# A change to a kernel

A Trainium2 kernel in raw Bass. Each change is traced through the code before it is run; then its result is given, and at the end why.

## The inputs

From the reference program:

~~~python
D_MODEL = 1024
BATCH = 1
SEQ = 512
DEPTH = 1
GRID_W = 64
CTX_LEN = 256
N_HEADS = 16
Q_RANK = 256
KV_RANK = 128
NOPE_DIM = 64
ROPE_DIM = 32
V_DIM = 64
ROPE_THETA = 10000.0
Q_BLOCK = 128
ATTN_SCALE = (NOPE_DIM + ROPE_DIM) ** -0.5
CONV_CH = D_MODEL
CONV_WIDTH = 31
CONV_HALF = CONV_WIDTH // 2
P_HEADS = 8
N_KEYS = 128
N_EXPERTS = N_KEYS * N_KEYS
P_DK = 256
P_TOPK = 16
P_CHUNK = 128
EPS = 1e-6
OFF_Q = 0
OFF_KV = Q_RANK
OFF_CONV = Q_RANK + KV_RANK + ROPE_DIM
OFF_GATE = OFF_CONV + 2 * CONV_CH
N_IN = OFF_GATE + 2 * D_MODEL
DEPTH_2 = 2
N_MIXERS = 2
N_A = (DEPTH_2 + 1) // 2
N_B = DEPTH_2 // 2
A_HEADS = 16
A_QK_DIM = 64
A_V_DIM = 64
A_KV_RANK = 256
IDX_HEADS = 8
IDX_DIM = 64
TOPK_MAX = 256
A_SPLITS = [A_HEADS * A_QK_DIM,
            A_HEADS * A_QK_DIM + A_KV_RANK,
            A_HEADS * A_QK_DIM + A_KV_RANK + IDX_HEADS * IDX_DIM,
            A_HEADS * A_QK_DIM + A_KV_RANK + IDX_HEADS * IDX_DIM + IDX_DIM]
A_IN = A_SPLITS[-1] + IDX_HEADS
def setup_inputs(seed=0):
    out = dict(first_inputs(seed))
    for name, value in second_inputs(seed + 1).items():
        if name != "x":
            out[name + "_2"] = value
    return out
def setup_inputs(seed=0):
    import zlib
    import numpy as np
    out = dict(_drawn_inputs(seed))
    spreads = {}
    factors = {'ctx': 3.555,
     'norm1_g': 5.769,
     'q_norm_g': 8.0,
     'kv_norm_g': 8.0,
     'conv_b': 6.969,
     'conv_ln_g': 5.741,
     'conv_ln_b': 8.0,
     'ada_b_2': 3.517,
     'a_kv_norm_2': 8.0,
     'b_subln_2': 8.0}
    for name, (base, spread) in spreads.items():
        noise = np.random.default_rng([zlib.crc32(name.encode()), seed]).standard_normal(out[name].shape)
        drawn = base * np.exp(spread * noise) if base else spread * noise
        out[name] = __import__('jax').numpy.asarray(drawn.astype(out[name].dtype))
    for name, factor in factors.items():
        out[name] = (out[name] * factor).astype(out[name].dtype)
    return out
~~~

## The kernel

This version passes the check below. Parts that the changes do not touch are left out, as marked.

~~~python
from contextlib import ExitStack
import numpy as np
import concourse.bass as bass
from concourse import mybir
F32 = mybir.dt.float32
F32R = mybir.dt.float32r
U32 = mybir.dt.uint32
ACT = mybir.ActivationFunctionType
ALU = mybir.AluOpType
AX = mybir.AxisListType
P = 128
D = 1024
KC = D // P
T = 512
TC = 256
TB = T // P
KEYS = T + TC
HEADS = 16
PAIRS = HEADS // 2
NOPE, ROPE, VD = 64, 32, 64
QK = NOPE + ROPE
# ... lines 22 to 28 stand in the diff
GB = ND // 32
GI = ND // 64
NORM_TILES = 78
IDX_H = 8
SEL = 128
FF = 4096
EPS1, EPS2 = 1e-6, 1e-5
NEG = -1e30
LOWEST = -3.0e38
TAKEN = -1.0e38
SCALE1 = float(QK) ** -0.5
SCALE2 = 64.0 ** -0.5
IW_SCALE = float(IDX_H) ** -0.5 * 64.0 ** -0.5
ALPHA = 4.0 ** 0.25
LAM_INIT = 0.8 - 0.6 * float(np.exp(-0.3))
BUCKETS = 32
GRID_W = 64
RING = 4
AHEAD = 3
BLOCKS = 8 * PAIRS
EARLY_CONV = 5 * (CONV_W + 1)
R_IN = 0
R_CONV = 1
R_GATE = R_CONV + 4
R_MLA = R_GATE + 4
R_WO = R_MLA + 2
R_PW = R_WO + 2
R_OUT = R_PW + 2
R_PQ = R_OUT + 2
# ... lines 58 to 64 stand in the diff
R_MLP1 = R_AWO + 2
R_DIFF = R_MLP1 + 16
R_BWO = R_DIFF + 6
# ... lines 68 to 78 stand in the diff
MLA_MODS = 32
_cols = {}
_at = 0
for _name, _n in [("c", 8 * 4), ("b_mod", 48), ("ada_b", 96), ("norm1_g", 8), ("norm2_g", 8),
                  ("q_norm_g", 2), ("kv_norm_g", 1), ("conv_w", 8 * CONV_W), ("conv_b", 8),
                  ("conv_ln_g", 8), ("conv_ln_b", 8), ("final_g", 8), ("ln_g", 32), ("ln_b", 32),
                  ("a_kv_norm", 2), ("b_subln", 1)]:
    _cols[_name] = _at
    _at += _n
PACK = _at
BIAS_Z = 640
def build(nc, w_all, w_mods, w_modr, c_rows, x_t, ctx_t, pack, trig, trig_q, sub_keys, rel_bias, bias_hot, b_lambda, w_uv, out):
    gates_dram = nc.dram_tensor("gates_scratch", [16, P, T], F32).ap()
    peer_gate_dram = nc.dram_tensor("peer_gate_scratch", [GB, P, P * 32], F32).ap()
    act_dram = nc.dram_tensor("act_scratch", [CHUNK_ROUNDS, P, RING, ND], F32).ap()
    bias_row_dram = nc.dram_tensor("bias_row_scratch", [HEADS, P, BIAS_Z], F32)
    bias_rows = bias_row_dram.ap()
    with ExitStack() as ctx:
        def sem(name):
            return ctx.enter_context(nc.semaphore(name))
        base = (nc.sbuf_base + 127) // 128 * 128
        def at(kb, name, shape, dt=F32):
            return nc.alloc_sbuf_tensor_at(name, shape, dt, offset=base + int(kb * 1024))
        raw = [at(4 * j, f"raw{j}", [P, 8, P]) for j in range(RING)]
        w_hi = [at(16 + 4 * j, f"w_hi{j}", [P, 8, P], F32R) for j in range(RING)]
        w_lo = [at(32 + 4 * j, f"w_lo{j}", [P, 8, P], F32R) for j in range(RING)]
        mod_in = [at(48 + 4 * j, f"mod_in{j}", [P, D]) for j in range(2)]
        mod_up = [at(kb, f"mod_up{q}", [P, 2, MOD_UP * P]) for q, kb in enumerate((72, 88, 125.5 + 17, 125.5 + 63))]
        X = at(56, "X", [P, KC, T])
        RH = at(72, "RH", [P, KC, T], F32R)
        RL = at(88, "RL", [P, KC, T], F32R)
        sq = [at(104 + 2 * j, f"sq{j}", [P, T]) for j in range(2)]
        root = at(108, "root", [P, T])
        rinv = at(110, "rinv", [P, T])
        t_sb = [at(112 + 2 * j, f"t_sb{j}", [P, T]) for j in range(2)]
        f_sb = [at(116 + 2 * j, f"f_sb{j}", [P, T]) for j in range(2)]
        pk = at(120, "pk", [P, PACK])
        ident = at(122.5, "ident", [P, P])
        ones = at(123, "ones", [P, P])
        MOD = at(123.5, "MOD", [P, MOD_UP, 2])
# ... lines 119 to 123 left out
        psum_row = at(124.5, "psum_row", [P, 4])
# ... lines 125 to 128 left out
        S = 125.5
        ypad = at(S, "ypad", [P, KC, T + 2 * HALF_W])
        KT = [[at(S + kb + 3 * m, f"KT{x}_{m}", [P, KEYS]) for m in range(2)] for x, kb in enumerate((17, 70))]
# ... lines 132 to 136 left out
        CX = at(S + 39, "CX", [P, KC, TC])
        CH = at(S + 47, "CH", [P, KC, TC], F32R)
        CL = at(S + 55, "CL", [P, KC, TC], F32R)
        cqT = at(S + 63, "cqT", [P, 2, T])
        ckvT = at(S + 67, "ckvT", [P, KEYS])
        sig = [at(S + 70 + 2 * j, f"sig{j}", [P, T]) for j in range(2)]
        QT = [[at(kb + 2 * m, f"QT{x}_{m}", [P, T]) for m in range(2)] for x, kb in enumerate((S + 39, 107))]
        VT = at(S + 43, "VT", [P, KEYS])
        Vk = [at(kb, f"Vk{x}", [P, 6, P]) for x, kb in enumerate((S + 46, 104))]
        trig2 = at(S + 80, "trig2", [P, T])
        mrow = at(S + 47, "mrow", [P, T])
        cvec = at(118, "cvec", [P, 8, 32])
        rinvc = at(S + 79, "rinvc", [P, TC])
        Pm = [at(S + kb, f"Pm{j}", [P, KEYS]) for j, kb in enumerate((49, 52, 67))]
        PT = at(S + 55, "PT", [P, 6, T])
        Mg = at(S + 17, "Mg", [P, KC, T])
        gate_sb = at(S + 33, "gate_sb", [P, KC, T])
        VH = at(S + 49, "VH", [P, KC, T], F32R)
        VL = at(S + 65, "VL", [P, KC, T], F32R)
        SK = at(S, "SK", [P, 16, P])
        qs = [at(S + 8 + 2 * j, f"qs{j}", [P, T]) for j in range(2)]
        left = at(S + 12, "left", [P, TB, NK])
        cand = at(S + 14, "cand", [P, TB, 256])
        cand2 = at(S + 18, "cand2", [P, TB, 256])
        hit = at(S + 22, "hit", [P, TB, 256])
        top_v = [at(S + 26 + m / 4, f"top_v{m}", [P, TB, TOPK]) for m in range(2)]
        top_i = [at(S + 26.5 + m / 4, f"top_i{m}", [P, TB, TOPK], U32) for m in range(2)]
        top_f = [at(S + 27 + m / 4, f"top_f{m}", [P, TB, TOPK]) for m in range(2)]
        best = at(S + 27.5, "best", [P, TB, TOPK])
        best_i = at(S + 27.75, "best_i", [P, TB, TOPK], U32)
        half_i = [at(S + 28 + m / 4, f"half_i{m}", [P, TB, TOPK], U32) for m in range(2)]
        half_f = [at(S + 28.5 + m / 4, f"half_f{m}", [P, TB, TOPK]) for m in range(2)]
        zsum = at(S + 29, "zsum", [P, TB * PEER_H])
        zmax = at(S + 29.25, "zmax", [P, TB * PEER_H])
        E = [at(S + 76 + 2 * m, f"E{m}", [P, TB, PEER_H, TOPK]) for m in range(3)]
        crow = at(S + 76, "crow", [P, D])
        sc_sb = [at(S + 32 + 2 * g, f"sc_sb{g}", [P, TB, NK]) for g in range(16)]
        act_out = [at(104 + 2 * c, f"act_out{c}", [P, ND]) for c in range(RING)]
        Gs = [at(S + 16 * j, f"Gs{j}", [P, P, 32]) for j in range(2)]
# ... lines 176 to 193 stand in the diff
        KVH = at(S, "KVH", [P, 2, T], F32R)
        KVL = at(S + 4, "KVL", [P, 2, T], F32R)
        M = [None] + [at(S + 8 + 2 * b, f"M{b + 1}", [P, T], F32R) for b in range(3)]
        ident_r = at(104, "ident_r", [P, P], F32R)
        kvT = at(S + 14, "kvT", [P, 2, T])
        iqT = at(S + 18, "iqT", [P, 4, T])
        ikT = at(S + 26, "ikT", [P, T])
        iwT = at(S + 28, "iwT", [P, T])
        IW = at(S + 30, "IW", [P, TB, IDX_H])
        top8 = at(S + 30.25, "top8", [P, 4, 8])
        score = [None] + [at(S + 31 + 2 * b, f"score{b + 1}", [P, T]) for b in range(3)]
        hotz = at(S + 38, "hotz", [BUCKETS + 1, BIAS_Z])
        relb = at(S + 40.5, "relb", [BUCKETS + 1, HEADS])
        lb_sb = at(S + 34, "lb_sb", [P, 256])
        brow = at(S + 41, "brow", [HEADS, BIAS_Z])
        Tb = [at(S + 14 + 2 * j, f"Tb{j}", [P, T]) for j in range(4)]
        Qa = at(S + 46, "Qa", [P, PAIRS, T])
        Ka = at(S + 62, "Ka", [P, PAIRS, T])
        Va = [at(kb, f"Va{p}", [P, TB, P]) for p, kb in
              enumerate((S + 22, S + 24, S + 28, 106, 112, 114, 116, 118))]
        q2 = [at(kb, f"q2_{j}", [P, T]) for j, kb in enumerate((S + 22, 106))]
        k2 = [at(kb, f"k2_{j}", [P, T]) for j, kb in enumerate((S + 24, 114))]
        vT2 = at(S + 26, "vT2", [P, T])
        v2 = [at(kb, f"v2_{j}", [P, TB, P]) for j, kb in enumerate((S + 28, 118))]
        ss = [at(S + 30 + 2 * j, f"ss{j}", [P, T]) for j in range(2)]
        P2 = [at(S + kb, f"P2_{j}", [P, T]) for j, kb in enumerate((34, 36, 78, 80))]
        E2 = P2 + ss
        PT2 = [at(kb, f"PT2_{j}", [P, TB, T]) for j, kb in enumerate((S + 38, 48))]
        OH = at(S + 46, "OH", [P, KC, T], F32R)
        OL = at(S + 62, "OL", [P, KC, T], F32R)
        HH = at(S, "HH", [P, 16, T], F32R)
        HL = at(S + 32, "HL", [P, 16, T], F32R)
        Y2 = at(S + 64, "Y2", [P, KC, T])
        ps = ctx.enter_context(nc.psum_tensor("ps", [P, 8, T], F32))
        psf = ps[:].rearrange("p b t -> p (b t)")
        def bank(b, n=T):
            return psf[:, b * T:b * T + n]
        def col(name, k=0, n=1):
            c = _cols[name] + k
# ... lines 233 to 268 left out
        act_saved = [sem(f"act_saved{x}") for x in range(2)]
# ... lines 270 to 311 left out
        def product(slot, weight_tiles, out_ap, rhs_pairs, start=True, stop=True):
            last = None
            n = len(weight_tiles)
            for x, (k, (rh, rl)) in enumerate(zip(weight_tiles, rhs_pairs)):
# ... lines 316 to 365 left out
        def dve_total(dve, tl, total, w):
            for k in range(1, KC):
                dve.wait_ge(sq_done, tl["sq"] + k + 1)
                nc.vector.tensor_tensor(total[:, 0:w], sq[0][:, 0:w] if k == 1 else total[:, 0:w],
                                        sq[k % 2][:, 0:w], ALU.add).then_inc(sq_used, 1)
# ... lines 371 to 434 left out
        def dve_centre(dve, tl, src, b=5):
            tl["mean"] += 1
            dve.wait_ge(sums_done, tl["mean"])
            nc.vector.tensor_scalar(rinv[:], bank(b), 1.0 / D, None, ALU.mult)
# ... lines 439 to 461 left out
        def _(sp):
# ... lines 463 to 484 left out
            sp.dma_start(crow[:], bass.AP(c_rows.tensor, 0, [[0, P], [1, D]])).then_inc(crow_in, 16)
# ... lines 486 to 492 left out
            with sp.Fori(R_MLA + 4, R_UV) as r:
                for j in range(RING):
                    weights(r, j)
            for j in range(RING):
                weights(R_UV, j)
            for x in range(2):
                modulation(MLA_MODS + x, x)
            for u in range(3):
                weights(R_UV + 1, u)
            with sp.Fori(0, LATE) as i:
                for c in range(RING):
                    weights(i + (R_UV + 1 + (c + 3) // RING), (c + 3) % RING)
                    modulation(i * 4 + (MLA_MODS + 2 + c), c % 2)
            with sp.Fori(0, MOD_ROUNDS) as q:
                weights(q + (R_D + 1), 3)
                modulation(q * 2 + (MLA_MODS + 4 * LATE + 2), 0)
                weights(q + (R_D + 2), 0)
                weights(q + (R_D + 2), 1)
                modulation(q * 2 + (MLA_MODS + 4 * LATE + 3), 1)
                weights(q + (R_D + 2), 2)
            weights(R_D + MOD_ROUNDS + 1, 3)
            with sp.Fori(R_D + MOD_ROUNDS + 2, R_DSA_IN) as r:
                for j in range(RING):
                    weights(r, j)
            for u in range(3 * RING + 1):
                weights(R_DSA_IN + u // RING, u % RING)
                if u >= 7:
                    modulation(MODX_N - 13 + u, (u - 7) % 2)
            for j in range(1, RING):
                weights(R_DSA_IN + 3, j)
            with sp.Fori(R_DSA_IN + 4, ROUNDS + 1) as r:
                for j in range(RING):
                    weights(r, j)
            for k in range(KC):
                sp.wait_ge(norm_f, NORM_TILES - KC + k + 1)
                sp.dma_start(out[:, k, :], X[:, k, :]).then_inc(out_done, 16)
            sp.wait_ge(out_done, 16 * KC)
        @block.gpsimd
        def _(pool):
            g = nc.gpsimd
            g.memset(cvec[:], 0.0).then_inc(cvec_zero, 1)
            g.memset(ones[:], 1.0)
            g.memset(ident[:], 0.0)
            g.memset(eps[:, 0:1], EPS1)
            g.memset(eps[:, 1:2], EPS2)
            g.memset(ypad[:], 0.0)
            g.iota(iota[:], pattern=[[1, P]], base=0, channel_multiplier=0,
                   allow_small_or_imprecise_dtypes=True).then_inc(iota_made, 1)
            pool.drain()
            g.affine_select(out=ident[:], in_=ident[:], compare_op=ALU.not_equal, fill=1.0, base=0,
                            pattern=[[-1, P]], channel_multiplier=1).then_inc(consts_made, 1)
            with pool.Fori(0, GI) as i:
                for b in range(2):
                    pool.wait_ge(g_evac, 16 * i + 8 * b + 8)
                    pool.dma_start(peer_gate_dram[i * 2 + b],
                                   Gs[b][:].rearrange("p e t -> p (e t)")).then_inc(g_out[b], 16)
# ... lines 549 to 557 stand in the diff
                                     bass.IndirectOffsetOnAxis(ap=pair_i[:, n:n + 1], axis=0)).then_inc(uv_in[n % 3], 16)
            gd = peer_gate_dram.rearrange("b p (r x) -> p b r x", x=P)
            for n in range(2):
                gather(n)
            for q in range(CHUNK_ROUNDS + 1):
                if q < CHUNK_ROUNDS:
                    if q >= 2:
                        pool.wait_ge(w_done, RING * (q - 1))
                    pool.dma_start(GL[q % 2][:], gd[:, :, q, :]).then_inc(gl_in[q % 2], 16)
                    for x in range(2):
                        pool.wait_ge(act_saved[x], 32 * (q + 1))
                    pool.dma_start(act_in[q % 2][:], act_dram[q]).then_inc(act_back[q % 2], 16)
                for n in range(max(PER * (q - 1) + 2, 2), min(PER * q + 2, NS)):
                    gather(n)
            for b in range(1, TB):
                pool.wait_ge(ix_scored, b)
                blk = score[b][:, b * P:(b + 1) * P]
                g.affine_select(out=blk, in_=blk, compare_op=ALU.is_ge, fill=LOWEST, base=0,
                                pattern=[[-1, P]], channel_multiplier=1).then_inc(ix_masked, 1)
            pool.wait_ge(bias_out, 16)
            for a in range(2):
                if a:
                    pool.wait_ge(unit_done, RING * R_DIFF)
                for p in range(PAIRS):
                    for m in range(2):
                        if p >= 2:
                            pool.wait_ge(att[a]["mx"], 8 * (p - 1))
                        src = bass.AP(bias_row_dram, (2 * p + m) * P * BIAS_Z + P - 1,
                                      [[BIAS_Z - 1, P], [1, T]])
                        pool.dma_start(Tb[2 * (p % 2) + m][:], src).then_inc(
                            bias_in[2 * (p % 2) + m], 16)
        def act_root_table(act):
            nc.scalar.activation(lam[:, 6:7], eps[:, 0:1], ACT.Sqrt)
        def act_residual_norm(act, tl, r0, layer, which):
            act_root_table(act)
            for n in range(8):
                hi_ahead(act, r0 + n // 4, n % 4)
            act_post(act, tl, layer, which)
        def act_post(act, tl, layer, which):
            act_squares(act, tl, xk, KC, T, act_centred(act, tl))
# ... lines 598 to 632 left out
        def act_selected(act):
            sc, A = nc.scalar, att[0]
            def exponential(u, m):
                w, x, c = (u % TB + 1) * P, 2 * u + m, (2 * u + m) % 4
                act.wait_ge(A["mx"], x + 1)
                sc.activation(E2[x % 6][:, 0:w], E2[x % 6][:, 0:w], ACT.Exp, bias=nmax[:, c:c + 1], scale=-1.0,
                              accum_out=psum_row[:, c:c + 1]).then_inc(A["ex"], 1)
# ... lines 640 to 662 left out
        def act_diff(act):
# ... lines 664 to 680 left out
            def exponentials(u):
                w, c = (u % TB + 1) * P, 2 * u % 4
                for m in range(2):
                    e = E2[(2 * u + m) % 6][:, 0:w]
                    act.wait_ge(A["mx"], 2 * u + m + 1)
                    sc.activation(e, e, ACT.Exp, bias=nmax[:, c + m:c + m + 1], scale=-1.0,
                                  accum_out=psum_row[:, c + m:c + m + 1]).then_inc(A["ex"], 1)
# ... lines 688 to 762 left out
        def _(act):
# ... lines 764 to 795 left out
            for n, (lo, w) in enumerate(((0, T), (T, TC))):
# ... lines 797 to 856 left out
            def exponential(t):
# ... lines 858 to 860 left out
                sc.activation(Pm[t % 3][:], bank(2 * (t % 2), KEYS), ACT.Exp, bias=nmax[:, t % 2:t % 2 + 1],
                              accum_out=psum_row[:, t % 2:t % 2 + 1]).then_inc(exp_done, 1)
# ... lines 863 to 945 left out
            def act_early(r, n, c, split=True):
# ... lines 947 to 949 left out
                act.wait_ge(act_saved[c % 2], 32 * n + 16 * (c // 2))
                sc.activation(act_out[c][:], bank(c, ND), ACT.Gelu).then_inc(up_free, 1)
                act.wait_ge(up_free, RING * n + c + 1 + RING)
                act.dma_start(act_dram[n, :, c, :], act_out[c][:]).then_inc(act_saved[c % 2], 16)
# ... lines 954 to 976 left out
            act.dma_start(crow2[:], bass.AP(c_rows.tensor, D, [[0, P], [1, D]])).then_inc(crow_in, 16)
# ... lines 978 to 995 left out
            with act.Fori(0, LATE - 1) as i:
                for c in range(RING):
                    act_early(i + R_UV, i + EARLY, c)
            def act_w(q, par, c):
                act.wait_ge(w_done, RING * q + c + 1)
                sc.activation(WH[par][:, c, :], wf[c % 2][:], ACT.Copy).then_inc(wh_done, 1)
            def pair_weight(n):
                act.wait_ge(dot_done, n + 1)
                sc.activation(pair_a[:, n % 4:n % 4 + 1], pair_s[:, n:n + 1], ACT.Gelu).then_inc(pair_ready, 1)
                act.wait_ge(pair_ready, 2 * n + 1)
                sc.activation(pair_w[:, n:n + 1], pair_a[:, n % 4:n % 4 + 1], ACT.Copy,
                              scale=pair_g[:, n:n + 1]).then_inc(pair_ready, 1)
            def act_down(q, par, more=True):
                for c in range(RING):
                    hi_ahead(act, q + R_D, c)
# ... lines 1011 to 1013 left out
                    if more and c in DOT_AT:
                        pair_weight(PER * (q + 1) + DOT_AT.index(c))
            for c in range(RING):
                act_early(R_D - 1, CHUNK_ROUNDS - 1, c)
                act_w(0, 0, c)
                if c in DOT_AT:
                    pair_weight(DOT_AT.index(c))
            for q in range(CHUNK_ROUNDS - 1):
                act_down(q, q % 2)
            act_root_table(act)
            act_down(CHUNK_ROUNDS - 1, 1, False)
            for n, k in enumerate(LAST_ORDER):
# ... lines 1026 to 1076 left out
        def dve_retrieve(dve, tl):
# ... lines 1078 to 1080 left out
            def pick(g, r, k0, k1, breaks):
# ... lines 1082 to 1109 left out
                for b in range(TB):
                    v.tensor_tensor(cand[:, b, :].rearrange("p (x y) -> p x y", x=TOPK),
                                    top_v[0][:, b, :].unsqueeze(2).to_broadcast([P, TOPK, TOPK]),
                                    top_v[1][:, b, :].unsqueeze(1).to_broadcast([P, TOPK, TOPK]), ALU.add)
# ... lines 1114 to 1139 left out
                for x in range(2):
                    for b in range(TB):
                        v.tensor_tensor(hit[:, b, :].rearrange("p (x y) -> p x y", x=TOPK),
                                        half_f[x][:, b, :].unsqueeze(2).to_broadcast([P, TOPK, TOPK]),
                                        io16, ALU.is_equal)
                    dve.drain()
                    splits(9 + 3 * x)
                    for b in range(TB):
                        hb = hit[:, b, :].rearrange("p (x y) -> p x y", x=TOPK)
                        v.tensor_tensor(hb, hb, top_f[x][:, b, :].unsqueeze(1).to_broadcast([P, TOPK, TOPK]),
                                        ALU.mult)
                    dve.drain()
                    splits(10 + 3 * x)
                    v.tensor_reduce(E[x][:, :, h, :], hit[:].rearrange("p b (x y) -> p b x y", x=TOPK),
                                    AX.X, ALU.add)
                    dve.drain()
                    splits(11 + 3 * x)
            for j in range(RING):
                lo_ahead(dve, R_PQ, j)
            for i in range(1, 4):
                for j, (k0, k1, breaks) in enumerate(((0, 1, 3), (1, 6, 15), (6, 7, 3), (7, 12, 15))):
                    pick(RING * i - RING + j, R_PQ + 3 * i - 2, k0, k1, breaks)
            for j, (k0, k1, breaks) in enumerate(((0, 1, 3), (1, 8, 15), (8, 9, 3), (9, 16, 15))):
                pick(12 + j, R_UP, k0, k1, breaks)
            bv = E[2][:].rearrange("p b h k -> p (b h) k")
            v.tensor_copy(zmax[:], bv[:, :, 0])
            dve.drain()
            v.tensor_tensor(bv, bv, zmax[:].unsqueeze(2).to_broadcast([P, TB * PEER_H, TOPK]), ALU.subtract)
            dve.drain().then_inc(z_ready, 1)
            dve.wait_ge(z_exp, 1)
            v.tensor_reduce(zsum[:], bv, AX.X, ALU.add)
            dve.drain()
            v.reciprocal(zsum[:], zsum[:])
            dve.drain()
            v.tensor_tensor(bv, bv, zsum[:].unsqueeze(2).to_broadcast([P, TB * PEER_H, TOPK]), ALU.mult)
            for c in range(2):
                lo_ahead(dve, R_UP + 4, c)
            dve.drain()
            for x in range(PARTS):
                tok, rows = slice(P - NS, P), slice(NS * x, NS * x + NS)
                hs = slice(PEER_H // PARTS * x, PEER_H // PARTS * (x + 1))
# ... lines 1181 to 1187 stand in the diff
        def dve_residual_norm(dve, tl, r0, layer, which):
            v = nc.vector
            g0 = 48 * layer + 16
            v.tensor_scalar(gain[:, :, 1], MOD2[:, g0:g0 + 8], 1.0, None, ALU.add)
            dve.drain()
            for n in range(8):
                lo_ahead(dve, r0 + n // 4, n % 4)
                dve.wait_ge(unit_done, RING * r0 + n + 1)
                v.scalar_tensor_tensor(X[:, n, :], bank(n % 4), gain[:, n, 1:2], X[:, n, :], ALU.mult,
                                       ALU.add).then_inc(x_made, 1)
            dve.drain()
            dve_post(dve, tl, layer, which)
        def dve_post(dve, tl, layer, which):
            v = nc.vector
            last = (layer, which) == (1, 1)
            c = (layer * 2 + which) * 8
            if not last:
                s0 = 48 * layer + 24 if which == 0 else 48
                g = gain[:, :, 0]
                v.tensor_scalar(g, MOD2[:, s0 + 8:s0 + 16], 1.0, None, ALU.add)
                dve.drain()
                v.tensor_tensor(shift[:], g, col("ln_b", c, 8), ALU.mult)
                dve.drain()
                v.tensor_tensor(g, g, col("ln_g", c, 8), ALU.mult)
                v.tensor_tensor(shift[:], shift[:], MOD2[:, s0:s0 + 8], ALU.add)
                dve.drain()
            dve_centre(dve, tl, xk, 5 if which == 0 else 0)
            dve_rinv(dve, tl, T)
            if last:
                dve_scaled(dve, tl, xk, KC, T)
            else:
                dve_scaled(dve, tl, xk, KC, T, rhk, rlk)
                for k in range(KC):
                    v.scalar_tensor_tensor(X[:, k, :], X[:, k, :], col("ln_g", c + k), rinv[:],
                                           ALU.mult, ALU.mult)
                dve.drain()
                for k in range(KC):
                    v.tensor_scalar(X[:, k, :], X[:, k, :], col("ln_b", c + k), ALPHA, ALU.add, ALU.mult)
        def bias_block(dve, a, p, m, b):
            if b == 0:
                dve.wait_ge(bias_in[2 * (p % 2) + m], 64 * a + 16 * (p // 2) + 16)
            return Tb[2 * (p % 2) + m][:, (TB - 1 - b) * P:TB * P]
        def dve_selected(dve):
            v, A = nc.vector, att[0]
            def biased(u, m):
# ... lines 1233 to 1238 left out
                v.tensor_tensor_reduce(E2[x % 6][:, 0:w], bank(x % 4, w), tb, -1.0, -LOWEST,
                                       ALU.add, ALU.min, nmax[:, c:c + 1]).then_inc(A["mx"], 1)
            def normalised(u):
                w, c = (u % TB + 1) * P, 2 * u % 4
                dve.wait_ge(A["ex"], 2 * u + 2)
                v.reciprocal(rrow[:, c:c + 2], psum_row[:, c:c + 2])
# ... lines 1245 to 1263 left out
        def dve_diff(dve):
            v, A = nc.vector, att[1]
            def biased(u):
# ... lines 1267 to 1270 left out
                for m in range(2):
                    tb = bias_block(dve, 1, p, m, b)
                    dve.wait_ge(A["s"], 2 * u + m + 1)
                    v.tensor_tensor_reduce(E2[(2 * u + m) % 6][:, 0:w], bank(m, w), tb, -1.0, -LOWEST,
                                           ALU.add, ALU.min, nmax[:, c + m:c + m + 1]).then_inc(A["mx"], 1)
            def normalised(u):
# ... lines 1277 to 1279 left out
                v.reciprocal(rrow[:, c:c + 2], psum_row[:, c:c + 2])
# ... lines 1281 to 1324 left out
        def dve_mlp(dve, tl, a, r0):
            v, L = nc.vector, mlp
            g0 = 48 * a + 40
            v.tensor_scalar(gain[:, :, 1], MOD2[:, g0:g0 + 8], 1.0, None, ALU.add)
            dve.drain()
            for i in range(2):
# ... lines 1331 to 1340 left out
                for n in range(16):
                    lo_ahead(dve, r0 + i * 8 + 4 + n // 4, n % 4)
                    if n % 2:
# ... lines 1344 to 1347 left out
                        else:
                            v.tensor_tensor(Y2[:, d, :], Y2[:, d, :], bank(4 + d % 4), ALU.add).then_inc(L["acc"], 1)
                            dve.drain()
                            v.scalar_tensor_tensor(X[:, d, :], Y2[:, d, :], gain[:, d, 1:2], X[:, d, :],
                                                   ALU.mult, ALU.add).then_inc(x_made, 1)
            dve.drain()
        @block.vector
        def _(dve):
# ... lines 1356 to 1368 left out
            for c in range(2):
                v.tensor_tensor(MOD[:, :, c].rearrange("p (n j) -> p n j", n=4),
                                bank(7).rearrange("p (j n x) -> p n j x", j=4, n=4)[:, :, :, c],
                                col("b_mod", 0, MOD_UP).rearrange("p (n j) -> p n j", n=4), ALU.add)
            dve.drain()
            for c in range(2):
                v.scalar_tensor_tensor(gain[:, :, c], MOD[:, 8:16, c], 1.0, col("norm1_g", 0, 8),
                                       ALU.add, ALU.mult)
# ... lines 1377 to 1399 left out
            for m in range(2):
                v.tensor_tensor(KT[0][m][NOPE:QK, 0:T], t_sb[0][NOPE:QK], t_sb[1][NOPE:QK], ALU.add)
                v.tensor_copy(KT[0][m][NOPE:QK, T:KEYS], ps[NOPE:QK, 6, 0:TC])
            dve.drain().then_inc(in_evac_d, 1)
            def taps(c, lo, hi):
                for t in range(lo, min(hi, CONV_W)):
# ... lines 1406 to 1408 left out
                    if t == 0:
                        dve.wait_ge(tap_done, 32 * c)
                        ins = v.tensor_scalar(acc[:], y, w, pk[:, bass.ds(c + _cols["conv_b"], 1)],
                                              ALU.mult, ALU.add)
                    elif t == 1:
                        ins = v.tensor_scalar(acc[:], y, w, None, ALU.mult)
                    else:
                        dve.wait_ge(tap_done, 32 * c + t - 1)
                        ins = v.scalar_tensor_tensor(acc[:], y, w, acc[:], ALU.mult, ALU.add)
                    ins.then_inc(tap_done, 1)
            def store_conv(c):
                dve.wait_ge(tap_done, 32 * c + CONV_W)
                v.tensor_tensor(ypad[:, c, 0:T], f_sb[0][:], f_sb[1][:], ALU.add).then_inc(tap_done, 1)
# ... lines 1422 to 1459 left out
            def rotated(p, b):
# ... lines 1461 to 1464 left out
                for m in range(2):
                    rows = slice(ROPE * m, ROPE * m + ROPE)
                    ins = v.tensor_tensor(QT[p % 2][m][NOPE:QK], t_sb[0][rows], t_sb[1][rows], ALU.add)
# ... lines 1468 to 1472 left out
            def normalised(t):
                dve.wait_ge(exp_done, t + 1)
                v.reciprocal(rrow[:, t % 2:t % 2 + 1], psum_row[:, t % 2:t % 2 + 1])
# ... lines 1476 to 1519 left out
            v.tensor_tensor(MODX[:, 0:MLA_MODS], MODX[:, 0:MLA_MODS], col("b_mod", MOD_UP, MLA_MODS), ALU.add)
# ... lines 1521 to 1541 left out
            for n in range(8):
# ... lines 1543 to 1550 left out
                v.tensor_tensor(Mg[:, n, :], Mg[:, n, :], f_sb[0][:], ALU.add).then_inc(pw_evac, 1)
# ... lines 1552 to 1554 left out
            v.scalar_tensor_tensor(gain[:, :, 0], MODX[:, 16:24], 1.0, col("norm2_g", 0, 8), ALU.add, ALU.mult)
            for n in range(8):
                lo_ahead(dve, R_OUT + n // 4, n % 4)
                dve.wait_ge(unit_done, RING * R_OUT + n + 1)
                v.scalar_tensor_tensor(X[:, n, :], bank(n % 4), MODX[:, n:n + 1], X[:, n, :],
                                       ALU.mult, ALU.add).then_inc(out_evac, 1)
# ... lines 1561 to 1580 left out
                lo_ahead(dve, R_G + GI, c)
            dve.wait_ge(e_tp, 5)
            for x in range(PARTS):
                v.tensor_copy(xrow[NS * x:NS * x + NS], psf[0:NS, 4 * T:4 * T + D])
            def weigh(q, par, c, loaded):
                if c == 0:
                    dve.wait_ge(gl_in[par], 16 * loaded)
                    dve.wait_ge(act_back[par], 16 * loaded)
                if not (isinstance(q, int) and RING * q + c < 2):
                    dve.wait_ge(wl_done, RING * q + c - 1)
                gl = GL[par][:, :, 32 * c:32 * c + 32]
                v.tensor_tensor(wf[c % 2][:].rearrange("p (b t) -> p b t", b=GB),
                                act_in[par][:, c, :].rearrange("p (b t) -> p b t", b=GB), gl,
                                ALU.mult).then_inc(w_done, 1)
            def weigh_low(q, par, c):
                dve.wait_ge(wh_done, RING * q + c + 1)
                v.tensor_tensor(WL[par][:, c, :], wf[c % 2][:], WH[par][:, c, :].bitcast(F32),
                                ALU.subtract).then_inc(wl_done, 1)
            def in_lo(r, c):
                lo_ahead(dve, r, c)
                n = MODX_N - 8 + RING * (r - R_DSA_IN) + c
                dve_mod(dve, n % 2, n // 2 + 1, MODX[:, n:n + 1], crow2)
            def up_lo(i, c):
                lo_ahead(dve, i + R_UV, c)
                dve_mod(dve, c % 2, i * 2 + (MLA_MODS // 2 + 1 + c // 2),
                        MODX[:, bass.ds(i * 4 + (MLA_MODS + c), 1)], crow2)
            def down_mod(q, y):
                n = MLA_MODS + 4 * LATE + 2 * q + y
                dve_mod(dve, y, n // 2 + 1, MODX[:, n:n + 1], crow2)
            def dot(n):
                dve.wait_ge(uv_in[n % 3], 16 * (n // 3) + 16)
                v.scalar_tensor_tensor(UV[n % 3][:, 0:D], UV[n % 3][:, 0:D], 1.0, xrow[:], ALU.mult, ALU.mult,
                                       accum_out=pair_s[:, n:n + 1]).then_inc(dot_done, 1)
            def gathered(n):
                dve.wait_ge(pair_ready, 2 * n + 2)
                w = pair_w[:, n:n + 1]
                if n:
                    dve.wait_ge(acc_done, n)
                    ins = v.scalar_tensor_tensor(Y[:], UV[n % 3][:, D:2 * D], w, Y[:], ALU.mult, ALU.add)
                else:
# ... lines 1621 to 1630 stand in the diff
                    if loaded is not None:
                        if c % 2 == 0:
                            weigh(q + 1, 1 - par, c, loaded)
                            weigh(q + 1, 1 - par, c + 1, loaded)
                        else:
                            weigh_low(q + 1, 1 - par, c - 1)
                            weigh_low(q + 1, 1 - par, c)
                    if loaded is not None:
                        pair_step(q + 1, c)
                    if mods and c % 2 == 0:
                        down_mod(q, c // 2)
            dve.wait_ge(crow_done, 2)
            with dve.Fori(0, LATE - 1) as i:
                for c in range(RING):
                    up_lo(i, c)
            for c in range(RING):
                up_lo(LATE - 1, c)
                weigh(0, 0, c, 1)
                weigh_low(0, 0, c)
                pair_step(0, c)
# ... lines 1651 to 1656 stand in the diff
                v.scalar_tensor_tensor(X[:, k, :], bank(k), MODX[:, 24 + k:25 + k], X[:, k, :],
                                       ALU.mult, ALU.add).then_inc(x_made, 1)
            v.tensor_tensor(MOD2[:, 0:48], MOD2[:, 0:48], col("ada_b", 0, 48), ALU.add)
            dve.drain()
            v.scalar_tensor_tensor(gain[:, :, 0], MOD2[:, 8:16], 1.0, col("final_g", 0, 8), ALU.add, ALU.mult)
            dve.drain()
            dve_rinv(dve, tl, T)
            dve_scaled(dve, tl, xk, KC, T, rhk, rlk)
            v.tensor_scalar(gain[:, :, 1], col("final_g", 0, 8), ALPHA, None, ALU.mult)
            dve.drain()
            for k in range(KC):
                v.scalar_tensor_tensor(X[:, k, :], X[:, k, :], gain[:, k, 1:2], rinv[:],
                                       ALU.mult, ALU.mult)
            v.memset(relb[BUCKETS:BUCKETS + 1, :], NEG).then_inc(relb_made, 1)
            for n in range(8):
                in_lo(R_DSA_IN + n // 4, n % 4)
            dve.drain()
            v.tensor_tensor(MOD2[:, 48:96], MOD2[:, 48:96], col("ada_b", 48, 48), ALU.add)
            dve.wait_ge(iw_tp, 1)
            v.tensor_copy(IW[:].rearrange("p b h -> p (b h)"), bank(5, TB * IDX_H))
            dve_rinv(dve, tl, T)
            for k in range(2):
                dve_scale(dve, tl, lambda x: kvT[:, x, :], k, T)
            for b in range(1, TB):
                w = (b + 1) * P
                if b == 2:
                    for k in range(2):
                        dve_low(dve, tl, lambda x: KVH[:, x, :], lambda x: KVL[:, x, :], k, T)
                for h in range(IDX_H):
                    n = (b - 1) * IDX_H + h
                    dve.wait_ge(ix_relu, n + 1)
                    if h == 0:
                        v.tensor_scalar(score[b][:, 0:w], sq[n % 2][:, 0:w], IW[:, b, h:h + 1], None,
                                        ALU.mult).then_inc(ix_add, 1)
                    else:
                        v.scalar_tensor_tensor(score[b][:, 0:w], sq[n % 2][:, 0:w], IW[:, b, h:h + 1],
                                               score[b][:, 0:w], ALU.mult, ALU.add).then_inc(ix_add, 1)
                    dve.wait_ge(ix_add, n + 1)
                dve.drain().then_inc(ix_scored, 1)
            dve.wait_ge(ix_masked, TB - 1)
# ... lines 1697 to 1708 left out
            v.tensor_copy(ident_r[:], ident[:])
# ... lines 1710 to 1719 left out
            v.tensor_reduce(lam[:, 0:2], ss[0][:, 0:128].rearrange("p (a b) -> p a b", a=2), AX.X,
                            ALU.add).then_inc(lam_exp, 1)
# ... lines 1722 to 1725 left out
            v.tensor_scalar(lam[:, 4:5], lam[:, 4:5], LAM_INIT, None, ALU.add)
# ... lines 1727 to 1731 left out
        def pe_sources(pe):
            A, main, kv = att[0], slab(RH, RL), slab(KVH, KVL, 0, 2)
            def flip(p):
# ... lines 1735 to 1739 left out
                for c in range(TB):
                    ins = nc.tensor.transpose(bank(2 + p % 2)[:, c * P:(c + 1) * P],
                                              vT2[:, c * P:(c + 1) * P], ident[:])
# ... lines 1743 to 1758 left out
        def pe_selected(pe):
# ... lines 1760 to 1780 left out
            def turn(u, m):
# ... lines 1782 to 1785 left out
                for c in range(b + 1):
                    ins = nc.tensor.transpose(bank(4 + m)[:, c * P:(c + 1) * P],
                                              E2[x % 6][:, c * P:(c + 1) * P], ident[:])
# ... lines 1789 to 1810 left out
        def pe_diff(pe, tl):
# ... lines 1812 to 1833 left out
            def flip(p):
                pe.wait_ge(A["v_ev"], p + 1)
                pe.wait_ge(A["k_ev"], p + 1)
                for c in range(TB):
                    ins = nc.tensor.transpose(bank(2)[:, c * P:(c + 1) * P],
                                              vT2[:, c * P:(c + 1) * P], ident[:])
# ... lines 1840 to 1852 left out
            def turn(u):
# ... lines 1854 to 1857 left out
                for c in range(b + 1):
                    ins = nc.tensor.transpose(bank(4 + u % 2)[:, c * P:(c + 1) * P],
                                              E2[2 * u % 6][:, c * P:(c + 1) * P], ident[:])
# ... lines 1861 to 1929 left out
        def _(pe):
# ... lines 1931 to 1944 left out
            for j in range(4):
                ins = nc.tensor.transpose(bank(7)[:, j * P:(j + 1) * P], mrow[:, j * P:(j + 1) * P], ident[:])
# ... lines 1947 to 1984 left out
            def piece(p, k, b):
# ... lines 1986 to 1998 left out
                else:
                    if k == 6:
                        pe.wait_ge(gen_out, 8 * p + 6)
                    for c in range(4) if k == 6 else range(4, 6):
                        ins = nc.tensor.transpose(bank(b)[:, c % 4 * P:(c % 4 + 1) * P],
                                                  VT[:, c * P:(c + 1) * P], ident[:])
# ... lines 2005 to 2017 left out
            def turn(t, x):
# ... lines 2019 to 2021 left out
                for c in range(3):
                    ins = nc.tensor.transpose(bank(4 + x)[:, c * P:(c + 1) * P],
                                              Pm[t % 3][:, (3 * x + c) * P:(3 * x + c + 1) * P], ident[:])
# ... lines 2025 to 2116 left out
            dense = [(RH[:, k, 0:ND], RL[:, k, 0:ND]) for k in range(KC)]
            def up_one(r, n, c):
                pe.wait_ge(up_free, RING * n + c + 1)
                pe.wait_ge(lo_done, RING * r + c + 1)
                product(c, range(8), bank(c, ND), dense).then_inc(unit_done, 1)
# ... lines 2122 to 2124 left out
            def down(q, par, first=False, last=False):
                for c in range(RING):
                    pe.wait_ge(wl_done, RING * q + c + 1)
                    pe.wait_ge(lo_done, RING * (q + R_D) + c + 1)
                    for d in (4, 5, 6, 7, 0, 1, 2, 3):
                        if first and c == 0 and d < RING:
                            pe.wait_ge(up_free, RING * CHUNK_ROUNDS + d + 1)
                        ins = product(c, (d,), bank(d, ND), [(WH[par][:, c, :], WL[par][:, c, :])],
# ... lines 2133 to 2149 left out
            for m in range(3):
                for b in range(TB):
                    ins = nc.tensor.transpose(bank(4 + m)[:, b * P:(b + 1) * P],
                                              E[m][:, b].rearrange("p h k -> p (h k)"), ident[:])
# ... lines 2154 to 2170 left out
            for k in range(KC):
                o = bank(4 + k // 4)[0:NS, k % 4 * P:(k % 4 + 1) * P]
                mm(o, RH[:, k, ND:T].bitcast(F32), ident[:], start=True, stop=False)
                ins = mm(o, RL[:, k, ND:T].bitcast(F32), ident[:], start=False, stop=True)
            ins.then_inc(e_tp, 1)
            with pe.Fori(0, LATE) as i:
                up(i + R_UV, i + EARLY)
            down(0, 0, True)
            down(1, 1)
            with pe.Fori(1, CHUNK_ROUNDS // 2 - 1) as i:
                for x in range(2):
                    down(2 * i + x, x)
            down(CHUNK_ROUNDS - 2, 0)
            down(CHUNK_ROUNDS - 1, 1, False, True)
            pe.wait_ge(acc_done, NS)
            for k in LAST_ORDER:
                ins = mm(bank(k)[:, ND:T], Y[:, k * P:(k + 1) * P], fold[:], start=True, stop=True)
# ... lines 2188 to 2197 left out
            for b in range(TB):
                ins = nc.tensor.transpose(bank(5)[:, b * IDX_H:(b + 1) * IDX_H],
                                          iwT[0:IDX_H, b * P:(b + 1) * P], ident[0:IDX_H, 0:IDX_H])
# ... lines 2201 to 2250 left out
def kernel(**inputs):
# ... lines 2252 to 2262 left out
    stream = [tiles(w_in[:, 0:384]), tiles(np.concatenate([zeros(D, NOPE), kr, kr[:, swap]], 1))]
    conv = tiles(w_in[:, 416:416 + 2 * D])
    stream.append(np.stack([conv[0:8], conv[8:16]], 1).reshape(16, P, 8, P))
    stream.append(tiles(w_in[:, 416 + 2 * D:416 + 4 * D]))
# ... lines 2267 to 2278 left out
    up, down = (x.reshape(CHUNK_ROUNDS, RING, P, 8, P) for x in (up, down))
# ... lines 2280 to 2283 left out
    stream += [up[n] for n in range(6, CHUNK_ROUNDS)]
    stream += [down[n] for n in range(CHUNK_ROUNDS)]
    wa = a["a_w_in_2"][0]
    ik = wa[:, 1792:1856]
    stream.append(tiles(np.concatenate([wa[:, 1024:1792], ik, ik, wa[:, 1856:1864], zeros(D, P - 8)], 1)))
# ... lines 2289 to 2291 left out
    stream.append(np.stack([tiles(wa[:, 0:D]), ukuv], 1).reshape(16, P, 8, P))
# ... lines 2293 to 2304 left out
    stream.append(np.stack([tiles(wb[:, D * x:D * (x + 1)]) for x in (1, 0, 2)], 1).reshape(24, P, 8, P))
# ... lines 2306 to 2312 left out
    w_modr = rest.T.reshape(MODX_N, P, D)
# ... lines 2314 to 2322 left out
    arrays = {
        "w_all": w_all, "w_mods": w_mods, "w_modr": w_modr,
        "c_rows": np.concatenate([a["c"].reshape(1, D), a["c_2"].reshape(1, D)], 0),
# ... lines 2326 to 2340 left out
    return np.ascontiguousarray(got.transpose(1, 0, 2).reshape(D, T).T).reshape(1, T, D)
~~~

## The check

Each version is built for the chip and then run in the instruction-level simulator with its race detector on. The run must end, and the outputs must be finite and agree with the reference within bounds. A version can fail by a data race, a semaphore race, a deadlock, NaN or inf, wrong values, a read of memory that it has not written, or a refusal by the build. The simulator fills memory that was never written with NaN and refuses most reads of bytes that still belong to an earlier tile.

## Change 1, to the kernel above

~~~diff
--- before.py
+++ after.py
@@ -22,7 +22,7 @@
 CONV_W = 31
 HALF_W = CONV_W // 2
 PEER_H, TOPK, NK = 8, 16, 128
-NS = 64
+NS = 128
 ND = T - NS
 PARTS = P // NS
 PER = NS // 32
@@ -58,7 +58,7 @@
 R_UP = R_PQ + 10
 R_G = R_UP + 5
 R_UV = R_G + GI + 1
-R_D = R_UV + 13
+R_D = R_UV + 14
 R_DSA_IN = R_D + 32
 R_DSA = R_DSA_IN + 2
 R_AWO = R_DSA + 4
@@ -68,11 +68,11 @@
 R_MLP2 = R_BWO + 2
 ROUNDS = R_MLP2 + 16
 CHUNK_ROUNDS = NK // RING
-DOT_AT = (0, 2)
-ACC_AT = (1, 3)
+DOT_AT = (0, 1, 2, 3)
+ACC_AT = (0, 1, 2, 3)
 EARLY = 12 + GI
 LATE = CHUNK_ROUNDS - EARLY
-MOD_ROUNDS = 18
+MOD_ROUNDS = 16
 LAST_ORDER = (4, 0, 1, 2, 3, 5, 6, 7)
 MOD_UP = 16
 MODX_N = 32 + 96
@@ -176,18 +176,18 @@
         A1 = [at(S + 32 + 4 * j, f"A1_{j}", [P, 8, P]) for j in range(4)]
         B1 = [at(S + 48 + 4 * j, f"B1_{j}", [P, 8, P]) for j in range(4)]
         ET = [at(S + 70 + 2 * m, f"ET{m}", [P, T]) for m in range(3)]
-        act_in = [at(S + 7 * j, f"act_in{j}", [P, RING, ND]) for j in range(2)]
-        GL = [at(S + 14 + 7 * j, f"GL{j}", [P, GB, P]) for j in range(2)]
-        WH = [at(S + 28 + 7 * j, f"WH{j}", [P, RING, ND], F32R) for j in range(2)]
-        WL = [at(S + 42 + 7 * j, f"WL{j}", [P, RING, ND], F32R) for j in range(2)]
-        UV = [at(kb, f"UV{j}", [P, 2 * D]) for j, kb in enumerate((S + 56, 112, 104))]
+        act_in = [at(S + 6 * j, f"act_in{j}", [P, RING, ND]) for j in range(2)]
+        GL = [at(S + 12 + 6 * j, f"GL{j}", [P, GB, P]) for j in range(2)]
+        WH = [at(S + 24 + 6 * j, f"WH{j}", [P, RING, ND], F32R) for j in range(2)]
+        WL = [at(S + 36 + 6 * j, f"WL{j}", [P, RING, ND], F32R) for j in range(2)]
+        UV = [at(kb, f"UV{j}", [P, 2 * D]) for j, kb in enumerate((S + 48, 112, S + 56))]
         pair_i = at(S + 64, "pair_i", [P, NS], U32)
         pair_g = at(S + 64 + NS / 256, "pair_g", [P, NS])
         pair_s = at(S + 64 + NS / 128, "pair_s", [P, NS])
         pair_w = at(S + 64 + 3 * NS / 256, "pair_w", [P, NS])
-        pair_a = at(S + 64 + NS / 64, "pair_a", [P, 4])
-        fold = at(S + 64.0625 + NS / 64, "fold", [P, NS])
-        wf = [at(S + 65.5 + 1.75 * j, f"wf{j}", [P, ND]) for j in range(2)]
+        pair_a = psum_row
+        fold = ident
+        wf = [at(S + 66 + 1.5 * j, f"wf{j}", [P, ND]) for j in range(2)]
         Y = at(S + 69, "Y", [P, D])
         xrow = at(S + 73, "xrow", [P, D])
         crow2 = at(S + 77, "crow2", [P, D])
@@ -549,9 +549,6 @@
             for b in range(2):
                 pool.wait_ge(g_out[b], 16 * GI)
             def gather(n):
-                if n == 2:
-                    for x in range(2):
-                        pool.wait_ge(act_saved[x], 32 * CHUNK_ROUNDS)
                 if n >= 3:
                     pool.wait_ge(acc_done, n - 2)
                 g.indirect_dma_start(UV[n % 3][:], None, w_uv,
@@ -1181,7 +1178,6 @@
                 of = lambda m: E[m][tok, TB - 1, hs, :].rearrange("p h k -> p (h k)")
                 v.scalar_tensor_tensor(pair_s[rows], of(0), float(NK), of(1), ALU.mult, ALU.add)
                 v.tensor_copy(pair_g[rows], of(2))
-            v.tensor_tensor(fold[:], ident[:, 0:NS], ident[:, NS:P], ALU.add)
             dve.drain()
             v.tensor_copy(pair_i[:], pair_s[:])
             dve.drain()
@@ -1621,10 +1617,10 @@
                     ins = v.tensor_scalar(Y[:], UV[n % 3][:, D:2 * D], w, None, ALU.mult)
                 ins.then_inc(acc_done, 1)
             def pair_step(r, c):
-                if c in ACC_AT:
-                    gathered(PER * r + ACC_AT.index(c))
-                if c in DOT_AT:
-                    dot(PER * r + DOT_AT.index(c))
+                n = PER * r + c
+                if n:
+                    gathered(n - 1)
+                dot(n)
             def down_lo(q, par, loaded=None, mods=False):
                 for c in range(RING):
                     lo_ahead(dve, q + R_D, c)
@@ -1651,6 +1647,7 @@
             for q in range(CHUNK_ROUNDS - 1):
                 down_lo(q, q % 2, (q + 1) // 2 + 1, q < MOD_ROUNDS)
             down_lo(CHUNK_ROUNDS - 1, 1)
+            gathered(NS - 1)
             dve.wait_ge(unit_done, RING * R_DSA_IN)
             dve.wait_ge(e_tp, 6)
             for k in LAST_ORDER:
~~~

### Trace

1. Inventory.
- Constants: NS 64→128, so ND = 384, PARTS = 1, PER = 4, GB = 12, GI = 6. R_D becomes R_UV + 14.
- DOT_AT and ACC_AT cover all four c. EARLY = 18, LATE = 14, MOD_ROUNDS = 16.
- Buffers: act_in, GL, WH, WL, UV and wf move. `pair_a = psum_row`, `fold = ident`.
- Pool: gather(2) loses its act_saved waits.
- DVE: the fold add goes; pair_step becomes gathered(n-1) then dot(n); a tail `gathered(NS - 1)` is added.

2. Rounds. Before, R_D - R_UP = 5+7+1+13 = 26; now it is 5+6+1+14 = 26. The host stream `up[n] for n in range(6, CHUNK_ROUNDS)` holds 26 rounds. R_UV = R_UP + 12 therefore carries up[18], and EARLY = 18. The last LATE trip, i = 13, takes up[31] at R_D - 1, and `act_early(R_D - 1, CHUNK_ROUNDS - 1, c)` names the same pair. The numbering agrees.

3. Modulation. DVE up_lo covers 32 + 4i + c for i = 0..13, which is 32..87. down_mod covers 88 + 2q + y for q = 0..15, which is 88..119. in_lo covers 120..127. SP loads 32 and 33, then 34..89 in the LATE loop, 90..121 in MOD_ROUNDS, and `MODX_N - 13 + u` for u = 7..12 gives 122..127. There is no gap and no repeat. SP weights: the LATE loop ends at (R_D+1, slot 2), the next loop begins at (R_D+1, slot 3), its last trip q = 15 ends at (R_D+17, slot 2), and then (R_D+17, slot 3) and R_D+18 follow. Contiguous.

4. Space, in KB from S. act_in is 4*384*4 B = 6 KB each, 0..12. GL is 12*128*4 B = 6 KB each, 12..24. WH is 24..36 and WL 36..48. UV0 is 48..56, UV2 56..64. pair_i is 64..64.5, pair_g 64.5..65, pair_s 65..65.5, pair_w 65.5..66. wf is 66..67.5 and 67.5..69, and Y starts at 69. Nothing in the new layout overlaps.

5. Do the first writes land on live data? UV0 and UV2 lie over B1 (48..64). Pool calls gather(0) only after `pool.wait_ge(g_out[b], 16 * GI)`. Those DMAs follow g_evac 16*6 = 96, hence the evacuation of every gate product that reads B1. WH and WL lie over Gs (0..32) and A1 (32..48). ACT writes WH after w_done, DVE raises that after gl_in, and pool issues GL after g_out. That chain orders all of them.

6. Was the removed act_saved wait still needed? It guarded UV2 at 104 over act_out (104..112). UV2 is now at S+56, so gather(2) no longer touches act_out. Could a later writer of sq or root at 104..112 lose its order with the saving DMAs? Pool at q = 31 waits `act_saved[x], 32 * (q + 1)` = 1024 on both before loading act_in. DVE waits act_back, and ACT waits w_done 128 in act_w(31). Every engine that later writes there is behind that. UV1 at 112 is unchanged.

7. Retrieval. tok = 0:128, hs = 0:8, and of(m) is [128,128], the same shape as pair_s[0:128]. Each token has 8*16 = 128 pairs, equal to NS. On PE, `o = bank(4 + k // 4)[0:NS, ...]` has 128 rows, and RH[:, k, 384:512] is a [128,128] lhsT. xrow copies 128 rows from banks 4 and 5. PE's down(0) next overwrites bank 4 after wl_done 1, which DVE raises after that copy. The dense half takes 0:384 and the gates take 12 blocks of 32 tokens, so all 512 tokens are covered once.

8. fold. With one part, every partition of Y is one token, so the sum of two halves becomes the plain identity. `mm(bank(k)[:, ND:T], Y[:, ...], fold[:])` has K = 128, M = 128, N = 128 and the same F32 type. Pool wrote ident at the start and printed code only reads it afterwards. Its start=True clears bits of the whole bank, not data, as the Trainium skill's PSUM page states; the down sums in 0:384 are finished by then, so they stay.

9. pair_a over psum_row. Both are [P,4] F32. MLA exponentials wrote it and DVE reciprocals read it long before; ACT's Gelu here follows dot_done, raised by DVE after those reads. The later exponentials on ACT follow the pair reads on ACT, with pair_ready waits and DVE waits between. Each Gelu is followed by `act.wait_ge(pair_ready, 2 * n + 1)`, so the copy reads its own finished value.

10. Gather counts. Pool q = 0 takes range(2, 2), empty. q = 1 takes 2..5, a middle q = 10 takes 38..41, and q = 32 takes 126 and 127. With gathers 0 and 1 that makes 128.
 Slot reuse: gather(n) waits acc_done n-2, the end of gathered(n-3), which used the same slot. gathered(n-3) itself followed pair_ready, which followed dot_done, so the dot's write of that slot is ordered too. Only one gather per uv_in semaphore is in flight.

11. Does pool block DVE? gather(4q+1) in pool trip q needs acc_done 4q-1, from gathered(4q-2) in pair_step(q-1, 3), inside down_lo(q-2). Trip q+1 then needs w_done 4q, also from down_lo(q-2), and loads GL for weigh(q+1) in down_lo(q), a whole round of slack.
 Within down_lo(q-1), dot(4q+2) needs gather(4q+2), waiting acc_done 4q from gathered(4q-1), done at c = 0 of the same round.
 Start: dot(2) at pair_step(0,2) needs gather(2) in trip 1, which waits only act_saved 64. gather(3) needs acc_done 1 from gathered(0) at c = 1. Trip 2 waits w_done 4, reached at c = 3. No cycle.

12. ACT against DVE. In the first section ACT at c runs act_early, act_w(c), pair_weight(c). DVE runs up_lo, weigh, weigh_low, gathered(c-1), dot(c). gathered(c-1) needs pair_weight(c-1), which ACT passed one c earlier; pair_weight(c) needs dot(c), which needs only earlier ACT work.
 In act_down the left-out lines 1011-1013 hold the act_w placement. pair_weight is printed after them, so the c = 1 and c = 3 pair waits come behind them. DVE's weigh_low at odd c precedes dot(4(q+1)+c). If those act_w calls sit at an even or the same c, nothing closes a loop. Their exact place is not shown.
 At c = 0, gathered(4q+3) needs the pair_weight that ACT issued at c = 3 of its previous round.

13. The end. down_lo(30) runs pair_step(31, 3): gathered(126), dot(127). ACT's pair_weight(127) stands in act_down(30). `gathered(NS - 1)` waits pair_ready 256, which is met, and gives acc_done 128, which PE awaits through `pe.wait_ge(acc_done, NS)`. At n = 0, `if n` skips gathered, and gathered(0) later initialises Y through its tensor_scalar branch. Each n accumulates once, after `acc_done, n`.

14. Removing the fold add leaves pair_s and pair_g written, then dve.drain(), then the pair_i copy. That order holds.

15. Weighing. No fault is found. The riskiest new access is the gather into UV2 at S+56 without its old waits; `pool.wait_ge(g_out[b], 16 * GI)` covers its first use and `pool.wait_ge(acc_done, n - 2)` each reuse. The remaining doubt is a hang through the hidden ACT lines or a hidden use of the old sizes. The forecast is a pass.

Verdict before the run: it passes the check (chance of passing: 86 in 100).

### Result

The version passed the check. It also gave the right result on a Trainium2 chip.

## Why change 1 passed

A near version deadlocked:

~~~text
DeadlockException: Deadlock detected!
simulate(): machine quiescent with 18 timeline(s) still parked — deadlock:
  core 0 I-10103: parked on SemWait { wait: SyncWait { sync_type: semaphore, id: 190, ant_name: Some("uv_in2"), wait_mode: sem_ge_imm, wait_value: Some(16), wait_reg: None }, receive_overhead_ns: 7 }
  core 0 I-18702: parked on SemWait { wait: SyncWait { sync_type: semaphore, id: 180, ant_name: Some("up_free"), wait_mode: sem_ge_imm, wait_value: Some(132), wait_reg: None }, receive_overhead_ns: 29 }
[cut]
~~~

From that version to this one:

~~~diff
--- before.py
+++ after.py
@@ -181,12 +181,12 @@
         WH = [at(S + 24 + 6 * j, f"WH{j}", [P, RING, ND], F32R) for j in range(2)]
         WL = [at(S + 36 + 6 * j, f"WL{j}", [P, RING, ND], F32R) for j in range(2)]
-        UV = [at(kb, f"UV{j}", [P, 2 * D]) for j, kb in enumerate((S + 48, 112, 104))]
+        UV = [at(kb, f"UV{j}", [P, 2 * D]) for j, kb in enumerate((S + 48, 112, S + 56))]
         pair_i = at(S + 64, "pair_i", [P, NS], U32)
         pair_g = at(S + 64 + NS / 256, "pair_g", [P, NS])
         pair_s = at(S + 64 + NS / 128, "pair_s", [P, NS])
         pair_w = at(S + 64 + 3 * NS / 256, "pair_w", [P, NS])
-        pair_a = at(S + 64 + NS / 64, "pair_a", [P, 4])
-        fold = at(S + 64.0625 + NS / 64, "fold", [P, NS])
-        wf = [at(S + 56 + 1.5 * j, f"wf{j}", [P, ND]) for j in range(2)]
+        pair_a = psum_row
+        fold = ident
+        wf = [at(S + 66 + 1.5 * j, f"wf{j}", [P, ND]) for j in range(2)]
         Y = at(S + 69, "Y", [P, D])
         xrow = at(S + 73, "xrow", [P, D])
@@ -550,7 +550,4 @@
                 pool.wait_ge(g_out[b], 16 * GI)
             def gather(n):
-                if n == 2:
-                    for x in range(2):
-                        pool.wait_ge(act_saved[x], 32 * CHUNK_ROUNDS)
                 if n >= 3:
                     pool.wait_ge(acc_done, n - 2)
@@ -1182,5 +1179,4 @@
                 v.scalar_tensor_tensor(pair_s[rows], of(0), float(NK), of(1), ALU.mult, ALU.add)
                 v.tensor_copy(pair_g[rows], of(2))
-            v.tensor_copy(fold[:], ident[:])
             dve.drain()
             v.tensor_copy(pair_i[:], pair_s[:])
~~~

The easiest place to break was the start of the pair loop. With `PER` = 4, `dot(2)` falls in `pair_step(0, 2)`, while `act_early(R_D - 1, CHUNK_ROUNDS - 1, c)` still has c = 3 to run.

In the near version UV2 at 104 overlay act_out, so `gather(2)` waited `act_saved[x], 32 * CHUNK_ROUNDS` (1024). That count includes the save of c = 3. ACT issues that save only after `pair_weight(2)`, which waits dot_done 3. `dot(2)` waits uv_in2 16, which `gather(2)` raises. This is a cycle.

The message shows uv_in2 >= 16, which is DVE in `dot(2)`. It also shows up_free >= 132 = 4*32 + 4, likely PE in `down(0, 0, True)` at d = 3, held by the missing Gelu of c = 3. The ACT and Pool waits are in the cut part, so their place is likely.

Here UV2 is at `S + 56`, off act_out, so the wait could go. `gather(2)` then needs only act_saved 64 from pool trip 1. Before change 1, `DOT_AT = (0, 2)` with `PER` = 2 put `dot(2)` in round 1, after every `act_early`. The deciding rule, that no wait may depend on work queued behind its own waiter, comes from the code.

The trace in hindsight. The forecast was right. Step 11 decided it: `dot(2) at pair_step(0,2) needs gather(2) in trip 1, which waits only act_saved 64`. Step 6 showed why the old wait could go. Step 15 named the UV2 gather without its old waits as riskiest, though for overwriting; the near run shows that keeping those waits deadlocks. Step 12 rested on left-out lines 1011-1013 for the place of `act_w`; the pass settles that doubt and the one in step 15 about hidden ACT lines or old sizes, in the simulator, and the chip result was right too.

To carry over. When a change makes more work per round move a buffer's first use earlier, check that the waits guarding its old aliased contents do not include an event that another engine issues only after that first use. If the buffer moves off the alias, check that the remaining waits cover its new neighbours.
